# A change to a kernel

A Trainium2 kernel in raw Bass. Each change is traced through the code before it is run; then its result is given, and at the end why.

## The inputs

From the reference program:

~~~python
D_MODEL = 1024
BATCH = 1
SEQ = 512
DEPTH = 2
N_MIX_HEADS = 16
HEAD_DIM = D_MODEL // N_MIX_HEADS
N_HEADS_DIL = 6
DILATED_PAIRS = ((128, 1), (512, 4), (2048, 16))
N_HEADS_DIFF = 4
DIFF_QK_DIM = HEAD_DIM // 2
N_HEADS_SB = 6
D_MIX = (N_HEADS_DIL + N_HEADS_DIFF + N_HEADS_SB) * HEAD_DIM
IN_SIZES = (N_HEADS_DIL * HEAD_DIM,) * 3 + (N_HEADS_DIFF * 2 * DIFF_QK_DIM,) * 2 + (N_HEADS_DIFF * HEAD_DIM,) + (N_HEADS_SB * HEAD_DIM,) * 3
D_IN = sum(IN_SIZES)
D_FF = 2816
Q_BLOCK = 128
NORM_EPS = 1e-6
N_NORMS = 6
D_MIX_2 = D_MODEL
HG_WIDTH = D_MIX_2 // 2
HG_HEAD_DIM = 128
HG_HEADS = HG_WIDTH // HG_HEAD_DIM
HG_CHUNK = 64
NSA_WIDTH = D_MIX_2 - HG_WIDTH
NSA_HEAD_DIM = 64
NSA_HEADS = NSA_WIDTH // NSA_HEAD_DIM
NSA_KV_GROUPS = 2
NSA_HPG = NSA_HEADS // NSA_KV_GROUPS
CMP_BLOCK = 32
CMP_STRIDE = 16
CMP_HIDDEN = 128
SLC_BLOCK = 64
SLC_TOPK = 16
SLC_LOCAL = 2
WINDOW = 512
Q_BLOCK_2 = 64
N_BUCKETS = 32
MAX_DISTANCE = 128
ALPHA = (2.0 * DEPTH) ** 0.25
def setup_inputs(seed=0):
    out = dict(first_inputs(seed))
    for name, value in second_inputs(seed + 1).items():
        if name != "x":
            out[name + "_2"] = value
    return out
def setup_inputs(seed=0):
    import zlib
    import numpy as np
    out = dict(_drawn_inputs(seed))
    spreads = {}
    factors = {'diff_subln_gain': 3.321,
     'hg_lb_param_2': 4.544,
     'hg_norm_w_2': 8.0,
     'cmp_pos_k_2': 64.0,
     'cmp_pos_v_2': 47.011,
     'rel_bias_2': 8.0}
    for name, (base, spread) in spreads.items():
        noise = np.random.default_rng([zlib.crc32(name.encode()), seed]).standard_normal(out[name].shape)
        drawn = base * np.exp(spread * noise) if base else spread * noise
        out[name] = __import__('jax').numpy.asarray(drawn.astype(out[name].dtype))
    for name, factor in factors.items():
        out[name] = (out[name] * factor).astype(out[name].dtype)
    return out
~~~

## The kernel

This version passes the check below. Parts that the changes do not touch are left out, as marked.

~~~python
from contextlib import ExitStack
import math
import numpy as np
import concourse.bass as bass
from concourse import mybir
F32 = mybir.dt.float32
F32R = mybir.dt.float32r
BF16 = mybir.dt.bfloat16
ALU = mybir.AluOpType
ACT = mybir.ActivationFunctionType
AX_X = mybir.AxisListType.X
P = 128
S = 512
NT = S // P
D = 1024
KD = D // P
# ... lines 17 to 20 left out
WIDE = KD * P
# ... lines 22 to 28 left out
DIL, DIFF, SB = 6, 4, 6
DH = 64
QA, KA, QB, KB, QC, KC = 0, 3, 6, 8, 10, 13
# ... lines 32 to 35 left out
NCMP = 31
# ... lines 37 to 41 left out
    def take(self, n):
        a = self.at
        self.at += n
        assert self.at <= self.width, (self.at, self.width)
        return self.tensor[:, a:self.at]
def triangle(a):
    return [0, 512, 896, 1152][a]
def build(nc, t):
    ctx = ExitStack()
    with ctx:
        bank = [ctx.enter_context(nc.psum_tensor(f"bank{i}", [P, 512], F32)) for i in range(8)]
# ... lines 53 to 80 left out
        projT = mix[:, 0:16 * S].rearrange("p (c s) -> p c s", c=16)
        nsem = {}
        def sem(name):
            nsem[name] = ctx.enter_context(nc.semaphore(name))
            return nsem[name]
# ... lines 86 to 112 left out
        bias_out = ctx.enter_context(nc.semaphore("bias_out"))
        r_steps = sem("r_steps")
        tp_free = sem("tp_free")
        vp_free = sem("vp_free")
        s_ready = sem("s_ready")
        p_max = sem("p_max")
# ... lines 119 to 124 stand in the diff
        o_taken = sem("o_taken")
        z_ready = sem("z_ready")
        z_abs = sem("z_abs")
        z_exp = sem("z_exp")
        z_ln = sem("z_ln")
        z_sp = sem("z_sp")
# ... lines 131 to 134 left out
        d_sq = sem("d_sq")
        d_sum = sem("d_sum")
# ... lines 137 to 170 left out
        sc = Layout(work, 3072)
        sq = sc.take(2 * S).rearrange("p (b s) -> p b s", b=2)
        lnv = sc.take(S)
        rs = sc.take(S)
        tmp = sc.take(2 * S).rearrange("p (b s) -> p b s", b=2)
# ... lines 176 to 179 left out
        onesD, blk64, negL, ident, negones = (mats[:, i, :] for i in (MEAN, HEAD_MEAN, NEG_FROM, IDENT, NEG1))
        def slot_sem(eng, n, i=0, per=0):
            eng.wait_ge(slot_in[n % NSLOT], i * (16 * per // NSLOT) + 16 * (n // NSLOT + 1))
        def landed(eng, n, i=0, per=0):
# ... lines 184 to 189 left out
        def product(eng, out, n, c0, c1, hi, lo, first, last, per=0):
# ... lines 191 to 194 left out
        def load(eng, n, src, width, i=0, per=0):
# ... lines 196 to 214 left out
        def hi(eng, n, width=WIDE, i=0, per=0):
# ... lines 216 to 220 left out
            eng.activation(parts_of(n, per)[0][:, 0:width], ring[:, n % NSLOT, 0:width], ACT.Copy).then_inc(w_hi, 1)
        def lo(eng, n, width=WIDE, i=0, per=0):
# ... lines 223 to 235 left out
        def add_squares(eng, r, m, i=0, per=0):
            eng.wait_ge(sq_ready, i * per + (8 * r + m + 1))
            if m == 0:
                eng.tensor_copy(acc, sq[:, 0, :]).then_inc(sq_used, 1)
# ... lines 240 to 245 left out
            eng.tensor_tensor(acc, acc, sq[:, m % 2, :], ALU.add).then_inc(sq_used, 1)
        def sum_x_squares(eng, p):
            eng.wait_ge(xsq_ready, 8 * p + 8)
            eng.tensor_reduce(acc, yT[:, :, :].rearrange("p c s -> p s c"), AX_X, ALU.add).then_inc(xsq_summed, 1)
        def pe_stat_out(eng, r):
# ... lines 251 to 253 left out
            eng.matmul(bank[6][:, :], onesD, sq[:, 1, :], start=False, stop=True,
                       skip_group_check=True).then_inc(stat_ready, 1)
        def pe_stat_in(eng, p, columns=False):
# ... lines 257 to 262 left out
        def act_root(eng, q, eps, on=6):
# ... lines 264 to 270 left out
        def act_split(eng, xr, gains, squares):
            for m in range(KD):
# ... lines 273 to 276 left out
                if gains is None:
                    eng.activation(hH[:, m, :], xT[:, m, :], ACT.Copy).then_inc(h_hi, 1)
                else:
                    eng.activation(hH[:, m, :], xT[:, m, :], ACT.Copy, scale=gains[:, m:m + 1]).then_inc(h_hi, 1)
                if squares:
                    eng.activation(yT[:, m, :], xT[:, m, :], ACT.Square).then_inc(xsq_ready, 1)
        def rest(eng, h0, m, gains):
# ... lines 284 to 286 left out
            else:
                eng.scalar_tensor_tensor(hL[:, m, :], xT[:, m, :], gains[:, m:m + 1], hH[:, m, :],
                                         ALU.mult, ALU.subtract).then_inc(h_ready, 1)
        def normed(eng, n, m, g, b):
            if n + m >= 2:
                eng.wait_ge(x_ready, n + m - 1)
            eng.scalar_tensor_tensor(tmp[:, m % 2, :], yT[:, m, :], g[:, m:m + 1], rs,
                                     ALU.mult, ALU.mult).then_inc(t_ready, 1)
            if m == 0:
                eng.wait_ge(t_ready, n + 1)
                if b is None:
                    eng.tensor_tensor(xT[:, 0, :], xT[:, 0, :], tmp[:, 0, :], ALU.add).then_inc(x_ready, 1)
                else:
                    eng.tensor_scalar(xT[:, 0, :], tmp[:, 0, :], b[:, 0:1], None, ALU.add).then_inc(x_ready, 1)
        def dve_post(eng, q, n, g, h0=None, gains=None, b=None):
# ... lines 302 to 307 left out
        def pool_post(eng, n):
            for m in range(1, KD):
                eng.wait_ge(t_ready, n + m + 1)
                eng.tensor_tensor(xT[:, m, :], xT[:, m, :], tmp[:, m % 2, :], ALU.add).then_inc(x_ready, 1)
        def pair_of(eng, n, h0, banks=(0, 2)):
            landed(eng, n + 1)
            for kc in range(KD):
                eng.wait_ge(h_ready, h0 + kc + 1)
                for u, out in enumerate(bank[b][:, :] for b in banks):
                    mm = product(eng, out, n + u, kc * P, (kc + 1) * P, hH[:, kc, :], hL[:, kc, :],
                                 kc == 0, kc == KD - 1)
                    if kc == KD - 1:
                        mm.then_inc(slots_done, 1)
        def pe_ffn(eng, c, n0, h0, free, stat=None):
            def slot(i, k, u, per=0):
                n = n0 + 2 * k + u
                landed(eng, n, i, 4)
                for kc in range(KD):
                    mm = product(eng, bank[k + 2 * u][:, :], n, kc * P, (kc + 1) * P,
                                 hH[:, kc, :], hL[:, kc, :], kc == 0, kc == KD - 1, per)
                mm.then_inc(slots_done, 1)
# ... lines 329 to 342 left out
            def down(m, i=0, per=0, first=False):
                free(eng, m, i, per)
                kc = 0
                for s, tiles_ in enumerate(DOWN):
                    n = n1 + 3 * m + s
                    landed(eng, n, i, 3 * per)
                    for b in range(tiles_):
                        if first and kc in (0, KF - 2, KF - 1):
                            eng.wait_ge(g_free, KF * (c + 1) + 2 - (2, 1, 0)[(0, KF - 2, KF - 1).index(kc)])
                        mm = product(eng, bank[4 + m % 2][:, :], n, b * P, (b + 1) * P,
                                     guH[:, kc, :], guL[:, kc, :], kc == 0, kc == KF - 1)
                        kc += 1
                    mm.then_inc(slots_done, 1)
# ... lines 356 to 370 left out
        def act_y(eng, r, n1, per_tile, m, i=0, per=0):
            eng.wait_ge(slots_done, i * (per * per_tile) + (n1 + per_tile * (m + 1)))
            eng.wait_ge(sq_used, i * per + (8 * r + m + 1))
            eng.activation(sq[:, m % 2, :], bank[4 + m % 2][:, :], ACT.Square).then_inc(sq_ready, 1)
        def dve_y(eng, r, m, i=0, per=0):
# ... lines 376 to 384 left out
        def act_silu(eng, c, n0, stat=None):
            def silu(k, i=0):
# ... lines 387 to 393 left out
                eng.activation(tmp[:, k, :], src, ACT.Silu).then_inc(silu_ready, 1)
# ... lines 395 to 409 left out
        def pool_silu(eng, n0):
            for k in range(0 if n0 else 1, 4):
                lo(eng, n0 + 2 + k)
            with eng.Fori(1, KF // 2) as i:
                for k in range(4):
                    lo(eng, n0 + 2 + k, WIDE, i, 4)
        def act_down(eng, n1, take):
            def pair(i, per):
                for m in range(2):
                    for s in range(3):
                        hi(eng, n1 + 3 * m + s + 2, WIDE, i, 3 * per)
# ... lines 421 to 423 left out
            for m in (KD - 2, KD - 1):
                for s in range(3):
                    hi(eng, n1 + 3 * m + s + 2, WIDE)
                take(m, 0, 0)
        def pool_down(eng, n1):
            with eng.Fori(0, KD // 2 - 1) as i:
                for s in range(6):
                    lo(eng, n1 + s + 2, WIDE, i, 6)
            for s in range(6):
                lo(eng, n1 + 3 * (KD - 2) + s + 2, WIDE)
# ... lines 434 to 440 left out
        def dve_ffn(eng, c, n0, scaled):
            steps = 3 if scaled else 2
            with eng.Fori(0, KF // 2) as i:
                for k in range(2):
# ... lines 445 to 447 left out
                    if scaled:
                        eng.wait_ge(slots_done, i * 4 + (n0 + 2 * k + 1))
                        eng.tensor_tensor(tmp[:, k, :], bank[k][:, :], rs, ALU.mult).then_inc(g_scaled, 1)
                    eng.wait_ge(slots_done, i * 4 + (n0 + 2 * k + 2))
                    if scaled:
                        eng.tensor_tensor(full, up, rs, ALU.mult).then_inc(gsteps, 1)
# ... lines 454 to 457 left out
                    eng.tensor_tensor(full, tmp[:, k, :], up, ALU.mult).then_inc(gsteps, 1)
                    eng.wait_ge(gsteps, i * (2 * steps) + (g + 1))
                    eng.tensor_copy(at_h, full).then_inc(gsteps, 1)
                    eng.wait_ge(gsteps, i * (2 * steps) + (g + 2))
                    eng.tensor_tensor(at_l, full, at_h, ALU.subtract).then_inc(g_free, 1)
        gcol = small[:, 0:48]
# ... lines 464 to 470 stand in the diff
                pair_of(eng, n0, h0, banks[0:2])
                j = a + 2
            for j in range(j, z):
                if j >= len(banks):
                    eng.wait_ge(tp_free, j - len(banks) + 1)
                n = n0 + j - a
                landed(eng, n)
                for kc in range(KD):
                    mm = product(eng, bank[banks[j % len(banks)]][:, :], n, kc * P, (kc + 1) * P,
                                 hH[:, kc, :], hL[:, kc, :], kc == 0, kc == KD - 1)
                mm.then_inc(slots_done, 1)
                if stat is not None and j == 2:
                    pe_stat_in(eng, stat, columns=True)
        def dve_proj_T(eng, n0, scales):
            for j, f in enumerate(scales):
                eng.wait_ge(slots_done, n0 + j + 1)
                eng.scalar_tensor_tensor(projT[:, j, :], bank[j % 3][:, :], f, rs,
                                         ALU.mult, ALU.mult).then_inc(tp_free, 1)
        def act_proj_T(eng, n0, a, z, place, scale, forget):
            for j in range(a, z):
# ... lines 491 to 493 left out
                eng.activation(projT[:, p, :], bank[T_BANKS[j % 2]][:, :], ACT.Copy, scale=scale(p)).then_inc(tp_free, 1)
                if n:
                    hi(eng, n + 2, width(n + 2))
                if forget:
                    act_forget(eng, j - a)
        def act_hi(eng, n0, slots):
            for n in range(n0, n0 + slots):
                hi(eng, n, width(n))
        def pe_proj_N(eng, n0, banks, w=512, per=(2, 2, 2, 2), taken=None):
            kc = 0
            for s, count in enumerate(per):
                n = n0 + s
                landed(eng, n)
                for k in range(count):
                    a, b = (v[:, k * w:(k + 1) * w] for v in parts_of(n))
                    for tile in range(NT):
                        out = bank[banks[tile]][:, 0:w]
                        if taken and kc == 0:
                            eng.wait_ge(vp_free, taken[tile])
                        x, y = (v[:, kc, tile * P:(tile + 1) * P] for v in (hH, hL))
                        eng.matmul(out, x, a, start=(kc == 0), stop=False)
                        eng.matmul(out, x, b, start=False, stop=False)
                        mm = eng.matmul(out, y, a, start=False, stop=(kc == KD - 1))
                    kc += 1
                mm.then_inc(slots_done, 1)
        def dve_proj_N(eng, n0, banks, dst, w=512, slots=4, scale=None):
            eng.wait_ge(slots_done, n0 + slots)
            for b in range(NT):
                if scale is None:
                    eng.tensor_copy(dst[:, b, :], bank[banks[b]][:, 0:w]).then_inc(vp_free, 1)
                else:
                    eng.tensor_scalar(dst[:, b, :], bank[banks[b]][:, 0:w], scale[:, b:b + 1], None,
                                      ALU.mult).then_inc(vp_free, 1)
        V1 = yT[:, :, :].rearrange("p c s -> p (c s)").rearrange("p (b n) -> p b n", b=NT)
        sc = Layout(mix, MW)
        sc.take(16 * S)
        tab1 = sc.take(10 * S).rearrange("p (h s) -> p h s", h=10)
        PR = 8
        prob = [sc.take(S) for _ in range(PR // 2)]
        probT = sc.take(4 * S * 2).rearrange("p (b j s) -> p b j s", b=2, j=NT)
        stat = sc.take(64)
# ... lines 535 to 541 stand in the diff
        dfull = sc.take(2 * S).rearrange("p (n s) -> p n s", n=2)
        negcol = small[:, 97:98]
        subg = small[:, 98:99]
# ... lines 545 to 631 stand in the diff
                else:
# ... lines 633 to 691 stand in the diff
                eng.wait_ge(o_taken, m + 1)
                eng.tensor_copy(hH[:, m, :], dfull[:, n, :]).then_inc(d_out, 1)
                eng.wait_ge(d_out, 2 * n + 1)
                eng.tensor_tensor(hL[:, m, :], dfull[:, n, :], hH[:, m, :], ALU.subtract).then_inc(d_out, 1)
        def zcols(a, c0, c1):
            return (c0 - 384, c1 - 384) if a == 3 else (c0, c1)
# ... lines 698 to 700 left out
        def pe_stick(eng):
            def z(h):
                q, kk, lo = QC + h // 2, KC + h // 2, (h % 2) * DH
                if h >= 2:
                    eng.wait_ge(z_w, 4 * (h - 1))
                for a in (0, 1, 3, 2):
                    c0, c1 = zcols(a, a * P, S)
                    eng.matmul(zb(h, a)[:, c0:c1], projT[lo:lo + DH, kk, a * P:(a + 1) * P],
                               projT[lo:lo + DH, q, a * P:S], start=(a != 3), stop=False,
                               skip_group_check=True)
                    mm = eng.matmul(zb(h, a)[:, c0:c0 + P], matsb[:, 0, :], matsb[:, 1, :],
                                    start=False, stop=True, skip_group_check=True)
                mm.then_inc(z_ready, 1)
            def cum(h):
                for n, b in enumerate(Z_ORDER):
                    eng.wait_ge(z_parts, 8 * h + 2 * n + 2)
                    for a in range(b + 1):
                        c0, c1 = zcols(a, b * P, S)
                        for part in (spH, spL):
                            mm = eng.matmul(zb(h, a)[:, c0:c1], negR[:, 0 if a == b else 1, :],
                                            part[:, h % 2, triangle(b):triangle(b) + (NT - b) * P],
                                            start=False, stop=True, skip_group_check=True)
                mm.then_inc(z_cum, 1)
# ... lines 724 to 730 stand in the diff
                                    wts[:, h % 2, triangle(a):triangle(a) + (NT - a) * P],
                                    start=(a == 0), stop=(a == NT - 1), skip_group_check=True)
# ... lines 733 to 740 stand in the diff
                if h >= 1:
                    pv(h - 1)
                if h + 2 < SB:
                    z(h + 2)
            pv(SB - 1)
        def dve_stick(eng):
            def take(pair):
                eng.wait_ge(o_hi, DIL // 2 + pair + 1)
                eng.tensor_tensor(hL[:, 5 + pair, :], bank[7][:, :], hH[:, 5 + pair, :],
                                  ALU.subtract).then_inc(o_taken, 1)
            def softplus(h, a):
                c0, c1 = zcols(a, a * P, S)
                sp = softp[:, h % 2, triangle(a):triangle(a) + c1 - c0]
                eng.scalar_tensor_tensor(sp, zb(h, a)[:, c0:c1], 0.0, sp, ALU.max, ALU.add).then_inc(z_sp, 1)
            for h in range(SB):
# ... lines 756 to 760 left out
                for n, b in enumerate(Z_ORDER):
                    if n + 1 < NT:
                        softplus(h, Z_ORDER[n + 1])
                    sp, high, low = (v[:, h % 2, triangle(b):triangle(b) + (NT - b) * P] for v in (softp, spH, spL))
# ... lines 765 to 771 left out
        def act_stick(eng):
            def first(h):
# ... lines 774 to 776 left out
                for a in range(NT):
                    c0, c1 = zcols(a, a * P, S)
                    t0 = triangle(a)
                    eng.activation(absz[:, t0:t0 + c1 - c0], zb(h, a)[:, c0:c1], ACT.Abs).then_inc(z_abs, 1)
                eng.wait_ge(z_abs, 4 * (h + 1))
                eng.activation(absz, absz, ACT.Exp, scale=-1.0).then_inc(z_exp, 1)
# ... lines 783 to 785 left out
                eng.activation(softp[:, h % 2, :], absz, ACT.Ln, bias=1.0).then_inc(z_ln, 1)
# ... lines 787 to 794 left out
            def take(pair):
                eng.wait_ge(z_pv, 2 * pair + 2)
                eng.activation(hH[:, 5 + pair, :], bank[7][:, :], ACT.Copy).then_inc(o_hi, 1)
# ... lines 798 to 805 left out
        def pe_out(eng, n0, free, made):
            def col(m):
                free(eng, m)
                landed(eng, n0 + m)
                for kc in range(KD):
                    if m == 0 and made[kc]:
                        eng.wait_ge(*made[kc])
                    mm = product(eng, bank[4 + m % 2][:, :], n0 + m, kc * P, (kc + 1) * P,
                                 hH[:, kc, :], hL[:, kc, :], kc == 0, kc == KD - 1)
                mm.then_inc(slots_done, 1)
# ... lines 816 to 819 left out
        def start_layer(block):
# ... lines 821 to 828 left out
            def _(sp):
                clear(sp, 0)
            @block.scalar
            def _(act):
                clear(act, 1)
            @block.vector
            def _(dve):
                clear(dve, 2)
            @block.gpsimd
            def _(pool):
# ... lines 839 to 842 left out
        with nc.Block() as block:
            @block.sync
            def _(sp):
# ... lines 846 to 866 left out
            def _(pe):
# ... lines 868 to 877 left out
            def _(act):
# ... lines 879 to 884 left out
            def _(dve):
                for n, c in enumerate((0, 320)):
# ... lines 887 to 894 left out
                dve.tensor_copy(matsb[:, 0, :], ident)
# ... lines 896 to 899 left out
            def _(pool):
# ... lines 901 to 903 left out
        FFN_SLOTS = 2 * KF + 3 * KD
        A, B = 2 * KF, 3 * KD
        n_ffn0, n_in = 0, FFN_SLOTS
        n_out = n_in + N_IN
# ... lines 908 to 910 left out
        spares.update((2, n_in + 2, n_ffn1 + 2, n_next + 2))
        def of_layer(layer, name):
            return t[name][bass.ds(layer, 1), :, :].rearrange("a p n -> (a p) n")
        with nc.Fori(0, DEPTH) as layer:
            with nc.Block() as block:
                @block.sync
                def _(sp):
# ... lines 918 to 923 left out
                    stream(sp, layer, t["w8_1"], A, 4, n_in, WIDE)
                    sp.wait_ge(slots_done, n_in)
                    sp.dma_start(tab1, t["table1"]).then_inc(tab_in, 16)
                    stream(sp, layer, t["w8_1"], A + 4, N_IN + KD - 4, n_in + 4, WIDE)
                    stream(sp, layer, t["w8_1"], A + N_IN + KD, A, n_ffn1, WIDE)
                    stream_down(sp, layer, t["down_1"], B, n_ffn1 + A)
                    stream(sp, layer, t["next_1"], 0, 4, n_next, WIDE)
                    slot_sem(sp, n_next + 3)
                @block.tensor
                def _(pe):
                    pe_ffn(pe, 0, n_ffn0, 0, rms_free(0), stat=0)
                    pe_stat_out(pe, 0)
# ... lines 936 to 942 stand in the diff
                           + [(o_taken, 6 + pair) for pair in range(3)])
                    pe_stat_out(pe, 1)
                    pe_ffn(pe, 1, n_ffn1, 16, rms_free(2), stat=2)
                    pe_stat_out(pe, 2)
                    pair_of(pe, n_next, 24)
                @block.scalar
                def _(act):
# ... lines 950 to 952 left out
                    act_hi(act, n_in + 2, 2)
# ... lines 954 to 957 left out
                    act_hi(act, n_in + 4, 22)
# ... lines 959 to 962 left out
                    for m in range(KD):
                        act_y(act, 1, n_out, 1, m)
                        hi(act, n_out + m + 2)
# ... lines 966 to 969 left out
                    hi(act, n_next + 2)
                @block.vector
                def _(dve):
                    sum_x_squares(dve, 0)
                    dve.wait_ge(par_in, 64)
                    dve.tensor_scalar(ghalf, gcol, 0.5, None, ALU.mult).then_inc(seq, 1)
                    dve.tensor_tensor(lamprod, lam_in[:, 0:64].rearrange("p (a n) -> p a n", a=2),
                                      lam_in[:, 64:128].rearrange("p (a n) -> p a n", a=2), ALU.mult).then_inc(seq, 1)
                    dve.wait_ge(seq, 2)
                    dve.tensor_reduce(lamtmp[:, 0:2], lamprod, AX_X, ALU.add).then_inc(seq, 1)
                    dve.tensor_scalar(subg, subg, small[:, 99:100], None, ALU.mult).then_inc(seq, 1)
# ... lines 981 to 988 left out
                    dve_proj_T(dve, n_in, [-DH ** -0.5] * 3 + [1.0] * 3 + [-32 ** -0.5] * 2 + [1.0] * 2
                               + [DH ** -0.5] * 3 + [1.0] * 3)
                    dve.wait_ge(r_steps, 2)
                    dve_proj_N(dve, n_in + 16, V_BANKS[0], V1[:, :, 0:512], scale=rcol)
                    dve_proj_N(dve, n_in + 20, V_BANKS[1], V1[:, :, 512:1024], scale=rcol)
# ... lines 994 to 996 left out
                    dve.tensor_scalar(negcol, lamtmp[:, 4:5], lam_in[:, 128:129], None, ALU.subtract).then_inc(seq, 1)
# ... lines 998 to 1010 left out
                def _(pool):
# ... lines 1012 to 1024 left out
        sc = Layout(mix, MW)
        sc.take(16 * S)
        forget_at = sc.at
        LF = sc.take(2048).rearrange("p (b n) -> p b n", b=NT)
        HV = sc.take(2048).rearrange("p (b n) -> p b n", b=NT)
# ... lines 1030 to 1048 left out
        sc.at = both_at
# ... lines 1050 to 1056 left out
        ST = sc.take(512).rearrange("p (r s) -> p r s", r=4)
# ... lines 1058 to 1062 left out
        QI = yflat[:, 3584:4096].rearrange("p (r s) -> p r s", r=4)
# ... lines 1064 to 1119 left out
        def dve_windows(eng):
            eng.wait_ge(tp_free, 2)
            for dst, j, pos_ in ((winK, KCM, posk), (winV, VCM, posv)):
                for g in range(2):
                    lo = g * DH
                    src = projT[lo:lo + DH, j, :].rearrange("p (n i) -> p i n", i=16)
                    for odd in range(2):
                        out = dst[odd * DH:(odd + 1) * DH, :, g * NCMP:(g + 1) * NCMP]
                        for half in range(2):
                            at_pos = pos_[lo:lo + DH, 16 * half + odd:16 * half + odd + 15:2]
                            eng.tensor_tensor(out[:, 8 * half:8 * half + 8, :],
                                              src[:, odd:odd + 15:2, half:half + NCMP],
                                              at_pos.unsqueeze(2).broadcast_to([DH, 8, NCMP]),
                                              ALU.add).then_inc(win, 1)
        def pe_compress(eng):
# ... lines 1135 to 1137 left out
            for kind, (w1, src) in enumerate(((w1k, winK), (w1v, winV))):
                for i in range(16):
                    mm = eng.matmul(bank[0][:, kind * 64:kind * 64 + 2 * NCMP], w1[:, i, :], src[:, i, :],
# ... lines 1141 to 1146 left out
            for g in range(2):
                mm = eng.matmul(bank[7][0:NCMP, g * DH:(g + 1) * DH], chid[:, 1, g * NCMP:(g + 1) * NCMP], w2v,
# ... lines 1149 to 1159 left out
        def pe_hgrn_keys(eng):
            eng.wait_ge(f_act, 8)
            for h in range(HG):
                for b in range(NT):
                    mm = eng.transpose(bank[2 + h][:, b * P:(b + 1) * P], kN[:, b, h * P:(h + 1) * P], ident)
# ... lines 1165 to 1183 left out
        def pe_hgrn(eng):
# ... lines 1185 to 1187 left out
            def decays(u):
# ... lines 1189 to 1191 left out
                for half in range(2):
                    mm = eng.matmul(bank[half][:, :], LF[:, b, h * P:(h + 1) * P],
                                    span[:, half * 512:half * 512 + 512], start=True, stop=True)
                mm.then_inc(dec_ready, 1)
            def scores(u):
                h, b = divmod(u, NT)
                eng.wait_ge(q_dec, 2 * u + 2)
                eng.wait_ge(k_dec, u + 1)
                if u:
                    eng.wait_ge(a_mask, 2 * u)
                for l in range(LEVELS):
                    eng.matmul(bank[2 + l // 4][:, (l % 4) * P:(l % 4 + 1) * P], KL[:, u % 2, l, :],
                               QR[:, u % 2, l, :], start=True, stop=True, skip_group_check=True)
                eng.matmul(bank[3][:, 3 * P:4 * P], kT[:, h, b * P:(b + 1) * P],
                           projT[:, HQ + h, b * P:(b + 1) * P], start=True, stop=True,
                           skip_group_check=True).then_inc(a_ready, 1)
# ... lines 1208 to 1216 left out
            def output(u):
# ... lines 1218 to 1222 left out
                mm = eng.matmul(o, HV[:, b, h * P:(h + 1) * P], scs[:, u % 2, :], start=True,
                                stop=(b == 0), skip_group_check=True)
                if b:
                    n = 3 * h + b - 1
                    eng.wait_ge(st_ready, n + 1)
                    mm = eng.matmul(o, ST[:, n % 4, :], QI[:, u % 4, :], start=False, stop=True,
                                    skip_group_check=True)
# ... lines 1230 to 1344 left out
        sc.at = both_at
        p3 = [sc.take(3 * S).rearrange("p (w s) -> p w s", w=3) for _ in range(2)]
        p3.append(mix[:, 0:3 * S].rearrange("p (w s) -> p w s", w=3))
        diag = mix[:, 3 * S:3 * S + 6 * P].rearrange("p (r w s) -> p r w s", r=2, w=3)
# ... lines 1349 to 1355 left out
        def pe_nsa(eng):
            eng.wait_ge(hout, 4)
            eng.wait_ge(c_done, 2)
            def scores(u):
                h, i = divmod(u, NT)
                g, hp = divmod(h, 4)
                lo = g * DH
                q = projT[lo:lo + DH, NQ + hp, i * P:(i + 1) * P]
                for w, (keys, n) in enumerate(((kcmp[lo:lo + DH, 0:cw(i)], cw(i)),
                                               (projT[lo:lo + DH, KSL, 0:(i + 1) * P], (i + 1) * P),
                                               (projT[lo:lo + DH, KWI, 0:(i + 1) * P], (i + 1) * P))):
                    if u:
                        eng.wait_ge(p_max, 3 * u + w - 2)
                    eng.matmul(bank[w][:, 0:n], q, keys, start=True, stop=True).then_inc(s_ready, 1)
            def turn(u):
                h, i = divmod(u, NT)
                for w in range(3):
# ... lines 1373 to 1375 left out
                    if w == 0:
                        mm = eng.matmul(bank[6][0:cw(i), 0:P], p3[u % 3][:, 0, 0:cw(i)], diag[:, u % 2, 0, :],
                                        start=True, stop=True)
                    else:
                        for j in range(i + 1):
                            mm = eng.matmul(bank[2 + w][:, j * P:(j + 1) * P],
# ... lines 1382 to 1384 left out
            def pv(h):
                g, pair, lo = h // 4, h // 2, (h % 2) * DH
                eng.wait_ge(p_back, 12 * (h + 1))
                if h % 2 == 0 and pair >= 2:
                    eng.wait_ge(o_taken, pair - 1)
                o = bank[5 + 2 * (pair % 2)]
                for w in range(2):
                    for j in range(NT):
                        eng.matmul(o[lo:lo + DH, j * P:S], vg[:, j, w * P + g * DH:w * P + (g + 1) * DH],
                                   pT[h % 2][:, w, j, j * P:S], start=(w == 0 and j == 0), stop=False,
                                   skip_group_check=True)
                for i in range(NT):
                    mm = eng.matmul(o[lo:lo + DH, i * P:(i + 1) * P], vcmp[0:cw(i), g * DH:(g + 1) * DH],
                                    probC[0:cw(i), h % 2, i * P:(i + 1) * P], start=False, stop=(i == NT - 1),
                                    skip_group_check=True)
                mm.then_inc(o_ready, 1)
# ... lines 1401 to 1457 left out
            def back(u):
                h, i = divmod(u, NT)
                if i == 0 and h >= 2:
                    eng.wait_ge(o_ready, h - 1)
                for w in range(3):
                    eng.wait_ge(p_turn, 3 * u + w + 1)
                    if w == 0:
                        eng.activation(probC[0:cw(i), h % 2, i * P:(i + 1) * P], bank[6][0:cw(i), 0:P],
                                       ACT.Copy).then_inc(p_back, 1)
                    else:
                        eng.activation(pT[h % 2][:, w - 1, 0:i + 1, i * P:(i + 1) * P],
                                       bank[2 + w][:, 0:(i + 1) * P].rearrange("p (j s) -> p j s", j=i + 1),
                                       ACT.Copy).then_inc(p_back, 1)
# ... lines 1471 to 1485 left out
        def dve_sum(eng, q, n1, per_tile, m, i=0, per=0):
# ... lines 1487 to 1492 left out
        def add_output(eng, q, m, i=0, per=0):
# ... lines 1494 to 1657 left out
    mult = np.where((dist >= 0) & (count > 0), count, 1)
# ... lines 1659 to 1756 left out
        hq, hf, hi, hg, nq, kc, vc, ks, vs, kw, vw, gt = (w_in_2[l][:, c[i]:c[i + 1]] for i in range(12))
# ... lines 1758 to 1767 left out
        ln.append(np.concatenate([by_partition(v[l]) for v in (ln1_g_2, ln1_b_2, ln2_g_2, ln2_b_2)], 1))
# ... lines 1769 to 1789 left out
~~~

## The check

Each version is built for the chip and then run in the instruction-level simulator with its race detector on. The run must end, and the outputs must be finite and agree with the reference within bounds. A version can fail by a data race, a semaphore race, a deadlock, NaN or inf, wrong values, a read of memory that it has not written, or a refusal by the build. The simulator fills memory that was never written with NaN and refuses most reads of bytes that still belong to an earlier tile.

## Change 1, to the kernel above

~~~diff
--- before.py
+++ after.py
@@ -119,6 +119,7 @@
         p_exp = sem("p_exp")
         p_rec = sem("p_rec")
         p_norm = sem("p_norm")
+        p_second = sem("p_second")
         p_turn = sem("p_turn")
         p_back = sem("p_back")
         o_ready = sem("o_ready")
@@ -464,7 +465,7 @@
         ghalf = small[:, 48:96]
         N_IN = 24
         T_BANKS = (0, 2)
-        V_BANKS = ((3, 4, 5, 6), (7, 3, 4, 5))
+        V_BANKS = ((3, 4, 5, 6), (7, 4, 5, 6))
         def pe_proj_T(eng, n0, a, z, banks, h0=None, stat=None):
             j = a
             if h0 is not None:
@@ -535,7 +536,6 @@
         absz = sc.take(1280)
         softp = sc.take(2560)
         prob += [softp[:, i * S:(i + 1) * S] for i in range(PR - PR // 2)]
-        diag = absz[:, 0:PR * P].rearrange("p (r n) -> p r n", r=PR)
         softp = softp.rearrange("p (r n) -> p r n", r=2)
         wts = probT.rearrange("p b j s -> p b (j s)")
         dsq = sc.take(S)
@@ -545,87 +545,91 @@
         lamtmp = small[:, 100:140]
         lam_in = small[:, 140:272]
         lamprod = small[:, 272:336].rearrange("p (a n) -> p a n", a=2)
-        units = [(h, i) for h in range(DIL + DIFF) for i in range(NT)]
-        maps = []
-        for u, (h, i) in enumerate(units):
-            maps += [(u, 0)] + ([(u, 1)] if h >= DIL else [])
-        def operands(h, w):
-            if h < DIL:
-                lo = (h % 2) * DH
-                return QA + h // 2, KA + h // 2, lo, lo + DH
-            g = h - DIL
-            lo = (g % 2) * DH + w * 32
-            return QB + g // 2, KB + g // 2, lo, lo + 32
+        PAIRS = (DIL + DIFF) // 2
+        units = [(pair, i) for pair in range(PAIRS) for i in range(NT)]
+        maps, first_map = [], []
+        for u, (pair, i) in enumerate(units):
+            first_map.append(len(maps))
+            maps += [(u, g, w) for w in range(1 if pair < DIL // 2 else 2) for g in range(2)]
+        TURNED, HEADS_OUT = (4, 5), 7
+        def operands(pair, g, w):
+            if pair < DIL // 2:
+                return QA + pair, KA + pair, g * DH, (g + 1) * DH
+            lo = g * DH + w * 32
+            return QB + pair - DIL // 2, KB + pair - DIL // 2, lo, lo + 32
+        LAG = 3
         def pe_soft(eng):
             eng.wait_ge(tp_free, 16)
-            def scores(k):
-                u, w = maps[k]
-                h, i = units[u]
-                q, kk, lo, hi = operands(h, w)
-                if k >= 3:
-                    eng.wait_ge(p_max, k - 2)
-                eng.matmul(bank[k % 3][:, 0:(i + 1) * P], projT[lo:hi, q, i * P:(i + 1) * P],
-                           projT[lo:hi, kk, 0:(i + 1) * P], start=True, stop=True).then_inc(s_ready, 1)
+            def scores(u):
+                pair, i = units[u]
+                for k in range(first_map[u], len(maps)):
+                    v, g, w = maps[k]
+                    if v != u:
+                        break
+                    q, kk, lo, hi = operands(pair, g, w)
+                    if k >= 4:
+                        eng.wait_ge(p_max, k - 3)
+                    eng.matmul(bank[k % 4][:, 0:(i + 1) * P], projT[lo:hi, q, i * P:(i + 1) * P],
+                               projT[lo:hi, kk, 0:(i + 1) * P], start=True, stop=True).then_inc(s_ready, 1)
             def turn(u):
-                h, i = units[u]
-                ks = [k for k, (v, _) in enumerate(maps) if v == u]
-                eng.wait_ge(p_norm, ks[-1] + 1)
+                pair, i = units[u]
                 if u == 0:
                     eng.wait_ge(vp_free, 8)
-                if u >= 2:
-                    eng.wait_ge(p_back, u - 1)
-                for j in range(i + 1):
-                    for k in ks:
-                        mm = eng.matmul(bank[3 + u % 2][:, j * P:(j + 1) * P], prob[k % PR][:, j * P:(j + 1) * P],
-                                        diag[:, k % PR, :], start=(k == ks[0]), stop=(k == ks[-1]),
-                                        skip_group_check=True)
-                mm.then_inc(p_turn, 1)
-            def pv(h):
-                pair = h // 2
-                eng.wait_ge(p_back, NT * (h + 1))
-                if h % 2 == 0 and pair >= 2:
-                    eng.wait_ge(o_taken, pair - 1)
-                lo = (h % 2) * DH
+                for g in range(2):
+                    eng.wait_ge(p_norm, 2 * u + g + 1)
+                    if u:
+                        eng.wait_ge(p_back, 2 * u + g - 1)
+                    for j in range(i + 1):
+                        mm = eng.transpose(bank[TURNED[g]][:, j * P:(j + 1) * P],
+                                           prob[(first_map[u] + g) % PR][:, j * P:(j + 1) * P], ident)
+                    mm.then_inc(p_turn, 1)
+            def pv(pair):
+                eng.wait_ge(p_back, 2 * NT * (pair + 1))
+                if pair:
+                    eng.wait_ge(o_taken, pair)
                 for j in range(NT):
-                    mm = eng.matmul(bank[5 + 2 * (pair % 2)][lo:lo + DH, j * P:S],
-                                    V1[:, j, h * DH:(h + 1) * DH], probT[:, h % 2, j, j * P:S],
-                                    start=(j == 0), stop=(j == NT - 1), skip_group_check=True)
+                    for g in range(2):
+                        h = 2 * pair + g
+                        mm = eng.matmul(bank[HEADS_OUT][g * DH:(g + 1) * DH, j * P:S],
+                                        V1[:, j, h * DH:(h + 1) * DH], probT[:, g, j, j * P:S],
+                                        start=(j == 0), stop=(j == NT - 1), skip_group_check=True)
                 mm.then_inc(o_ready, 1)
-            k = 0
-            LAG = 3
+            def mean_square(n):
+                eng.wait_ge(d_sq, n + 1)
+                eng.matmul(bank[6][:, :], blk64, dsq, start=True, stop=True).then_inc(d_sum, 1)
             for u in range(len(units) + LAG + 1):
                 if u < len(units):
-                    while k < len(maps) and maps[k][0] == u:
-                        scores(k)
-                        k += 1
-                if 0 <= u - LAG < len(units):
+                    scores(u)
+                if LAG <= u < len(units) + LAG:
                     turn(u - LAG)
-                v = u - LAG - 1
-                if v >= 0 and v % NT == NT - 1:
-                    pv(v // NT)
-                    if v // NT == DIL + 1 or v // NT == DIL + 3:
-                        pair = v // NT // 2
-                        eng.wait_ge(d_sq, pair - 2)
-                        eng.matmul(bank[6][:, :], blk64, dsq, start=True, stop=True).then_inc(d_sum, 1)
+                if u - LAG == NT * (DIL // 2 + 1) + 1:
+                    mean_square(0)
+                if u - LAG >= NT and (u - LAG) % NT == 0:
+                    pv((u - LAG) // NT - 1)
+            mean_square(1)
         def dve_soft(eng):
             def post(u):
-                h, i = units[u]
-                for k, (v, which) in enumerate(maps):
-                    if v != u:
-                        continue
-                    c = k % PR
-                    eng.wait_ge(p_exp, k + 1)
-                    eng.reciprocal(stat[:, 32 + c:33 + c], stat[:, 16 + c:17 + c]).then_inc(p_rec, 1)
-                    eng.wait_ge(p_rec, k + 1)
-                    eng.tensor_scalar(diag[:, c, :], ident, stat[:, 32 + c:33 + c], negcol if which else None,
-                                      ALU.mult, *([ALU.mult] if which else [])).then_inc(p_norm, 1)
-            def freed(k):
-                if k >= PR:
-                    v = maps[k - PR][0]
-                    eng.wait_ge(p_turn, v + 1)
-            k = 0
+                pair, i = units[u]
+                w = (i + 1) * P
+                c, n = first_map[u] % PR, 2 if pair < DIL // 2 else 4
+                eng.wait_ge(p_exp, first_map[u] + n)
+                eng.reciprocal(stat[:, 32 + c:32 + c + n], stat[:, 16 + c:16 + c + n]).then_inc(p_rec, 1)
+                eng.wait_ge(p_rec, u + 1)
+                if n == 4:
+                    for g in range(2):
+                        second = prob[c + 2 + g][:, 0:w]
+                        eng.tensor_scalar(second, second, stat[:, 34 + c + g:35 + c + g], negcol,
+                                          ALU.mult, ALU.mult).then_inc(p_second, 1)
+                for g in range(2):
+                    mine, r = prob[c + g][:, 0:w], stat[:, 32 + c + g:33 + c + g]
+                    if n == 4:
+                        eng.wait_ge(p_second, 2 * (u - NT * DIL // 2) + g + 1)
+                        eng.scalar_tensor_tensor(mine, mine, r, prob[c + 2 + g][:, 0:w],
+                                                 ALU.mult, ALU.add).then_inc(p_norm, 1)
+                    else:
+                        eng.tensor_scalar(mine, mine, r, None, ALU.mult).then_inc(p_norm, 1)
             def take(pair):
-                b = bank[5 + 2 * (pair % 2)][:, :]
+                b = bank[HEADS_OUT][:, :]
                 if pair < DIL // 2:
                     eng.wait_ge(o_hi, pair + 1)
                     eng.tensor_tensor(hL[:, pair, :], b, hH[:, pair, :], ALU.subtract).then_inc(o_taken, 1)
@@ -633,59 +637,67 @@
                     n = pair - DIL // 2
                     eng.wait_ge(d_rs, 2 * n + 2)
                     eng.scalar_tensor_tensor(dfull[:, n, :], b, subg, rs, ALU.mult, ALU.mult).then_inc(o_taken, 1)
-            for u in range(len(units) + 5):
-                if u >= 5 and (u - 5) % (2 * NT) == 2 * NT - 1:
-                    take((u - 5) // (2 * NT))
+            for u in range(len(units) + LAG + 2):
+                if u - LAG - 1 >= NT and (u - LAG - 1) % NT == 0:
+                    take((u - LAG - 1) // NT - 1)
                 if u < len(units):
-                    while k < len(maps) and maps[k][0] == u:
-                        h, i = units[u]
-                        w = (i + 1) * P
+                    pair, i = units[u]
+                    w = (i + 1) * P
+                    for k in range(first_map[u], len(maps)):
+                        v, g, which = maps[k]
+                        if v != u:
+                            break
                         eng.wait_ge(s_ready, k + 1)
-                        freed(k)
-                        eng.tensor_tensor_reduce(prob[k % PR][:, 0:w], bank[k % 3][:, 0:w],
-                                                 tab1[:, h, S - w:S], 1.0, 3.0e38, ALU.add, ALU.min,
+                        if k >= PR:
+                            eng.wait_ge(p_turn, 2 * (maps[k - PR][0] + 1))
+                        eng.tensor_tensor_reduce(prob[k % PR][:, 0:w], bank[k % 4][:, 0:w],
+                                                 tab1[:, 2 * pair + g, S - w:S], 1.0, 3.0e38, ALU.add, ALU.min,
                                                  stat[:, k % PR:k % PR + 1]).then_inc(p_max, 1)
-                        k += 1
                 if 1 <= u <= len(units):
                     post(u - 1)
         def act_soft(eng):
             def back(u):
-                h, i = units[u]
-                eng.wait_ge(p_turn, u + 1)
-                if h >= 2 and i == 0:
-                    eng.wait_ge(o_ready, h - 1)
-                eng.activation(probT[:, h % 2, 0:i + 1, i * P:(i + 1) * P],
-                               bank[3 + u % 2][:, 0:(i + 1) * P].rearrange("p (j s) -> p j s", j=i + 1),
-                               ACT.Copy).then_inc(p_back, 1)
+                pair, i = units[u]
+                for g in range(2):
+                    eng.wait_ge(p_turn, 2 * u + g + 1)
+                    if pair and i == 0:
+                        eng.wait_ge(o_ready, pair)
+                    eng.activation(probT[:, g, 0:i + 1, i * P:(i + 1) * P],
+                                   bank[TURNED[g]][:, 0:(i + 1) * P].rearrange("p (j s) -> p j s", j=i + 1),
+                                   ACT.Copy).then_inc(p_back, 1)
             def take(pair):
-                eng.wait_ge(o_ready, 2 * pair + 2)
-                b = bank[5 + 2 * (pair % 2)][:, :]
+                eng.wait_ge(o_ready, pair + 1)
+                b = bank[HEADS_OUT][:, :]
                 if pair < DIL // 2:
                     eng.activation(hH[:, pair, :], b, ACT.Copy).then_inc(o_hi, 1)
-                    return
-                n = pair - DIL // 2
-                eng.activation(dsq, b, ACT.Square).then_inc(d_sq, 1)
+                else:
+                    if pair > DIL // 2:
+                        eng.wait_ge(d_sum, pair - DIL // 2)
+                    eng.activation(dsq, b, ACT.Square).then_inc(d_sq, 1)
+            def root(n):
                 eng.wait_ge(d_sum, n + 1)
                 if n:
                     eng.wait_ge(o_taken, DIL // 2 + n)
                 eng.activation(lnv, bank[6][:, :], ACT.Ln, bias=EPS_RMS).then_inc(d_rs, 1)
                 eng.wait_ge(d_rs, 2 * n + 1)
                 eng.activation(rs, lnv, ACT.Exp, scale=-0.5).then_inc(d_rs, 1)
-            k = 0
-            for u in range(len(units) + 4):
+            for u in range(len(units) + LAG + 1):
                 if u < len(units):
-                    while k < len(maps) and maps[k][0] == u:
-                        h, i = units[u]
-                        w = (i + 1) * P
+                    w = (units[u][1] + 1) * P
+                    for k in range(first_map[u], len(maps)):
+                        if maps[k][0] != u:
+                            break
                         eng.wait_ge(p_max, k + 1)
                         eng.activation(prob[k % PR][:, 0:w], prob[k % PR][:, 0:w], ACT.Exp, scale=-1.0,
                                        bias=stat[:, k % PR:k % PR + 1],
                                        accum_out=stat[:, 16 + k % PR:17 + k % PR]).then_inc(p_exp, 1)
-                        k += 1
-                if 0 <= u - 3 < len(units):
-                    back(u - 3)
-                if u >= 4 and (u - 4) % (2 * NT) == 2 * NT - 1:
-                    take((u - 4) // (2 * NT))
+                if LAG <= u < len(units) + LAG:
+                    back(u - LAG)
+                if u - LAG >= NT and (u - LAG) % NT == 0:
+                    take((u - LAG) // NT - 1)
+                if u - LAG == NT * (DIL // 2 + 1) + 1:
+                    root(0)
+            root(1)
         def pool_diff(eng):
             for n in range(2):
                 m = DIL // 2 + n
@@ -724,7 +736,7 @@
             def pv(h):
                 eng.wait_ge(z_w, 4 * (h + 1))
                 pair, lo = h // 2, (h % 2) * DH
-                if h % 2 == 0 and pair >= 1:
+                if h % 2 == 0:
                     eng.wait_ge(o_taken, 5 + pair)
                 for a in range(NT):
                     mm = eng.matmul(bank[7][lo:lo + DH, a * P:S], V1[:, a, 640 + h * DH:640 + (h + 1) * DH],
@@ -733,8 +745,7 @@
                 mm.then_inc(z_pv, 1)
             eng.wait_ge(p_max, len(maps))
             z(0)
-            eng.wait_ge(p_back, len(units))
-            eng.wait_ge(o_taken, 5)
+            eng.wait_ge(p_back, 2 * len(units))
             z(1)
             for h in range(SB):
                 cum(h)
@@ -936,7 +947,7 @@
                     pe_proj_T(pe, n_in, 0, 16, (0, 1, 2), h0=8, stat=1)
                     pe.wait_ge(r_steps, 1)
                     pe_proj_N(pe, n_in + 16, V_BANKS[0])
-                    pe_proj_N(pe, n_in + 20, V_BANKS[1], taken=(1, 1, 2, 3))
+                    pe_proj_N(pe, n_in + 20, V_BANKS[1], taken=(1, 2, 3, 4))
                     pe_soft(pe)
                     pe_stick(pe)
                     pe_out(pe, n_out, rms_free(1), [(o_taken, 3), None, None, (d_out, 2), (d_out, 4)]
~~~

### Trace

1. The hunks, in order.
 - New semaphore `p_second`.
 - `V_BANKS[1]` becomes (7, 4, 5, 6).
 - `diag` over `absz` is removed.
 - `units` become (pair, i). `maps` become (u, g, w), with 2 maps per dilated unit and 4 per differential unit. `first_map`, `TURNED` = (4, 5), `HEADS_OUT` = 7 and `LAG` = 3 are set.
 - `pe_soft`: scores use banks 0-3, turns use banks 4 and 5 by `transpose`, pv uses bank 7 for both heads, and `mean_square` uses bank 6.
 - `dve_soft`: probabilities are normalised in place in `prob`; the slot wait is on `p_turn` in units of two; `take` reads bank 7.
 - `act_soft`: `back` runs twice per unit, with `take` and `root` split.
 - `pe_stick`: `o_taken` is waited for in `pv` from pair 0 on, and the start waits for `p_back` 40.
 - The main block: `taken=(1, 2, 3, 4)`.

2. V banks. The first group writes banks 3, 4, 5, 6, and `dve_proj_N` frees them at `vp_free` 1, 2, 3, 4. In the second group, bank 4 waits for 2, bank 5 for 3 and bank 6 for 4, each exact. Could scores map 3 write bank 3 before DVE has read it? PE has already passed `eng.wait_ge(vp_free, taken[tile])` with values 2 to 4, and bank 3 was read at value 1. Closed. Banks 4, 5 and 7 are held by `if u == 0: eng.wait_ge(vp_free, 8)` ahead of the first turn.

3. Sizes of the lists. Pairs 0-2 give units 0-11 with 2 maps each, so maps 0-23. Pairs 3-4 give units 12-19 with 4 maps each, so maps 24-55. `first_map[12]` = 24, `[13]` = 28, `[14]` = 32. Modulo `PR` = 8 the differential c is 0 or 4, so `prob[c + 2 + g]` reaches at most slot 7 and `stat[:, 32 + c:32 + c + n]` ends at 40 of 64. Heads `2 * pair + g` run 0 to 9, inside `tab1`. No index is out of bounds.

4. Arithmetic of a differential unit. Slots c, c+1 hold w = 0 for g = 0, 1, and slots c+2, c+3 hold w = 1. The reciprocals in `stat[:, 34 + c + g]` belong to w = 1 and are multiplied by `negcol`. Then `scalar_tensor_tensor(mine, mine, r, prob[c + 2 + g]...)` adds them. That equals the former sum of two matmuls against diagonals. The read after write is held by `p_second` at 2*(u-12)+g+1, and the count is 2 per unit. Closed.

5. Turns and copies back. `turn(u)` waits for `p_norm` 2u+g+1; `post` adds two per unit. Reuse of bank 4 or 5 waits for `p_back` 2u+g-1, which is exactly `back(u-1)` for the same g. For u = 4: 7 and 8. Closed. The transpose operands are a 128×128 block of `prob` and `ident`, the same form as in `pe_hgrn_keys`; the dtype of `mix` is in left out lines, so nothing is concluded from it.

6. pv. Both heads accumulate in bank 7 at once, g = 0 on partitions 0-63 and g = 1 on 64-127, with a start each at j = 0. Does one start clear the other's bits? The Trainium skill's PSUM page says the bits are cleared only on the quadrants written, and groups in different quadrants of one bank are independent. Closed. `pv(1)` waits for `o_taken` 1, after DVE `take(0)`.

7. Progress in the dilated part. DVE at u overwrites the slot of map k-8, which is unit u-4, and needs `p_turn` 2(u-3). `turn(u-4)` is issued in PE iteration u-1. PE there runs `scores(u-1)`, whose `p_max` needs maps of unit u-3 at most. At iteration 7 PE runs scores(7) (p_max 12), turn(4) and pv(0) (p_back 8). ACT `back(4)` waits for `o_ready` 1, and `back(3)` precedes it in ACT, so pv(0) can go. DVE `take(0)` at u = 8 waits for `o_hi` 1 from ACT iteration 7, which needs only `p_max` 16 and turn(4). No cycle.

8. Progress at the switch to four maps. Eight slots now hold two differential units instead of four two-map units, while `LAG` is still 3. Does the slot wait still come free?
 - PE iteration 12: scores(12), maps 24-27, wait up to `p_max` 24, given by DVE unit 11. Then turn(9), `p_turn` 20.
 - DVE u = 12: maps 24-27 reuse maps 16-19 of units 8 and 9, waiting for 18 and 20. Reached, `p_max` 28.
 - PE iteration 13: scores(13), maps 28-31, wait up to `p_max` 28. Reached. turn(10) follows and brings `p_turn` to 22; it needs `p_norm` 22 from post(10) at DVE u = 11, which has run.
 - DVE u = 13: maps 28 and 29 reuse maps 20 and 21 of unit 10 and wait for `p_turn` 22. Reached, `p_max` 30. Map 30 reuses map 22 of unit 11: `eng.wait_ge(p_turn, 2 * (maps[k - PR][0] + 1))` is 24.
 - PE iteration 14 starts with scores(14): map 32 waits for `p_max` 29 and map 33 for 30, both there. Map 34 waits by `eng.wait_ge(p_max, k - 3)` for 31, which is map 30's reduce.
 - `turn(11)`, the only source of `p_turn` 23 and 24, stands after `scores(u)` in that same iteration: `if LAG <= u < len(units) + LAG: turn(u - LAG)`.

9. Can anything break that cycle? `p_max` is incremented only by DVE's `tensor_tensor_reduce`, in order, and stands at 30. `p_turn` is incremented only by PE in `turn` and stands at 22. PE's wait for 31 is ahead of turn(11) in program order, and DVE's wait for 24 is ahead of map 30. The tensor engine's queue only lets weight loads pass; the Trainium skill's tensor page keeps matmuls in program order, so no transpose overtakes the blocked score. The cycle does not depend on timing. ACT is left waiting for `p_max` 31 as well and supplies neither count.

10. Would unit 13 be a special case? In steady state unit u needs turn(u-2), issued in PE iteration u+1 after scores(u+1), and scores(u+1) needs reduces of unit u. The same cycle would recur for units 14 to 18. It is structural.

11. The remaining places. In `pe_stick`, `pv` waits for `o_taken` 5 at pair 0, replacing the removed wait before z(1), ahead of the first bank 7 write there; `p_back` 40 equals 2*20. `root(1)` waits for `o_taken` 4, guarding `rs` against DVE's read. These come after the stop.

12. Weighing: bank reuse, slot indices, sums and flags close. One fault is certain on every schedule: PE at map 34 waits for `p_max` 31 while DVE at map 30 waits for `p_turn` 24. No race or wrong value was found before that point. The forecast is a deadlock in the first differential pair of layer 0.

Verdict before the run: it deadlocks (chance of passing: 2 in 100).

### Result

The version deadlocked.

~~~text
DeadlockException: Deadlock detected!
simulate(): machine quiescent with 40 timeline(s) still parked — deadlock:
  core 0 I-10810: parked on SemWait { wait: SyncWait { sync_type: semaphore, id: 103, ant_name: Some("w_lo"), wait_mode: sem_ge_reg, wait_value: None, wait_reg: Some("SP_tmp_596") }, receive_overhead_ns: 0 }
  core 0 I-2085: parked on SemWait { wait: SyncWait { sync_type: semaphore, id: 136, ant_name: Some("p_max"), wait_mode: sem_ge_imm, wait_value: Some(31), wait_reg: None }, receive_overhead_ns: 29 }
  core 0 I-3685: parked on SemWait { wait: SyncWait { sync_type: semaphore, id: 136, ant_name: Some("p_max"), wait_mode: sem_ge_imm, wait_value: Some(31), wait_reg: None }, receive_overhead_ns: 8 }
[cut]
~~~

## Trying a fix

Step 8 found it: both printed waits for `p_max` 31 fit PE's score and ACT; DVE's wait for `p_turn` 24 is not among the printed lines. `LAG = 3` must become 2, for `turn` and `back` alike; DVE's `take` must keep its place, or `take(3)` blocks reduces that `root(0)` needs.

~~~diff
--- before.py
+++ after.py
@@ -558,5 +558,5 @@
             lo = g * DH + w * 32
             return QB + pair - DIL // 2, KB + pair - DIL // 2, lo, lo + 32
-        LAG = 3
+        LAG = 2
         def pe_soft(eng):
             eng.wait_ge(tp_free, 16)
@@ -638,7 +638,7 @@
                     eng.wait_ge(d_rs, 2 * n + 2)
                     eng.scalar_tensor_tensor(dfull[:, n, :], b, subg, rs, ALU.mult, ALU.mult).then_inc(o_taken, 1)
-            for u in range(len(units) + LAG + 2):
-                if u - LAG - 1 >= NT and (u - LAG - 1) % NT == 0:
-                    take((u - LAG - 1) // NT - 1)
+            for u in range(len(units) + LAG + 3):
+                if u - LAG - 2 >= NT and (u - LAG - 2) % NT == 0:
+                    take((u - LAG - 2) // NT - 1)
                 if u < len(units):
                     pair, i = units[u]
~~~

turn(11) now precedes scores(14), and unit u's reduces find turn(u-2) issued before scores(u+1). ACT's back(u-3) precedes turn(u-2). DVE takes pair 3 at u = 20, while `root(0)` runs at ACT's u = 19, after the reduces of unit 19. All loops still reach pair 4, and every semaphore total stays. The risk left is a fault in the later stages or left-out lines that the early stop hid. Chance of passing: 88 in 100.

The patched version passed the check.

The pass confirms that nothing the stop had hid fails in the simulator; the patched version was not run on a chip. It cures the fault and adds no wait. It gives up one unit of distance between scores and turns, in the dilated pairs too, where `LAG = 3` was sound. The cause's two uses of "must" are too strong: `turn` and `back` moved ahead of `scores` and the exponentials, or `take` behind its iteration's reduces, would also serve. Neither hunk was tested alone.

## Why change 1 failed

The rule comes from the code: a slot may be refilled only after the turn of the unit that used it, and PE must be able to reach that turn. Before the change a unit had at most two maps, so `PR` = 8 slots spanned at least four units, and the turn a refill waited for lay in a PE iteration already behind the scores in question.

A chip would hang too (not run): the debugging page of the Trainium skill names unsatisfiable semaphore waits as a cause of kernel hangs.

The trace in hindsight. The forecast was right, by the real cause. Steps 8 to 10 decided it and hold when recounted.

Step 7 has one slip. It says that `o_hi` 1 "needs only `p_max` 16 and turn(4)". ACT's `take(0)` also waits for `o_ready` 1, from `pv(0)`. That count is available, so the conclusion stands.

Step 5 left the dtype of `mix` open, as it lies in left-out lines. The patched version keeps the transposes and passed, so the build and the simulator accept them. It also keeps the `V_BANKS` order and the in-place normalisation.

To carry over. When a change alters the maps per unit, the number of slots or the lag of the turns, recount which turn frees each slot, and check that the turn is issued before any score whose wait needs the refill of that slot.
